# A change to a kernel

A Trainium2 kernel in raw Bass. Each change is traced through the code before it is run; then its result is given, and at the end why.

## The inputs

From the reference program:

~~~python
D_MODEL = 2048
BATCH = 1
SEQ = 512
DEPTH = 1
D_INNER = D_MODEL
GLA_WIDTH = D_INNER // 2
GLA_HEADS = 4
GLA_HEAD_V = GLA_WIDTH // GLA_HEADS
GLA_HEAD_K = GLA_HEAD_V // 2
GLA_KEY_WIDTH = GLA_HEADS * GLA_HEAD_K
GLA_LOWRANK = 16
GLA_TAU = 16.0
HGRN_WIDTH = D_INNER - GLA_WIDTH
HGRN_EXPAND = 128
HGRN_HEADS = HGRN_WIDTH // HGRN_EXPAND
HGRN_HEAD_V = HGRN_WIDTH // HGRN_HEADS
CHUNK = 64
EPS = 1e-6
SPLIT_SIZES = (GLA_KEY_WIDTH, GLA_KEY_WIDTH, GLA_WIDTH, GLA_WIDTH, GLA_LOWRANK,
               HGRN_WIDTH, HGRN_WIDTH, HGRN_WIDTH, HGRN_WIDTH)
D_PROJ = sum(SPLIT_SIZES)
kernel_name = "hymba_gla_hgrn2_parallel_layer"
_drawn_inputs = setup_inputs
def setup_inputs(seed: int = 0) -> dict:
    key = jax.random.key(seed)
    ks = jax.random.split(key, 12)
    f32 = jnp.float32
    x = jax.random.normal(ks[0], (BATCH, SEQ, D_MODEL), f32)
    norm_w = 1.0 + 0.02 * jax.random.normal(ks[1], (DEPTH, D_MODEL), f32)
    w_in = jax.random.normal(ks[2], (DEPTH, D_MODEL, D_PROJ), f32) * D_MODEL ** -0.5
    gla_w_up = jax.random.normal(ks[3], (DEPTH, GLA_LOWRANK, GLA_KEY_WIDTH), f32) * GLA_LOWRANK ** -0.5
    gla_b_up = 0.1 * jax.random.normal(ks[4], (DEPTH, GLA_KEY_WIDTH), f32)
    gla_norm_w = 1.0 + 0.02 * jax.random.normal(ks[5], (DEPTH, GLA_WIDTH), f32)
    hgrn_lb_logits = 0.5 * jax.random.normal(ks[6], (DEPTH + 1, HGRN_WIDTH), f32)
    hgrn_norm_w = 1.0 + 0.02 * jax.random.normal(ks[7], (DEPTH, HGRN_WIDTH), f32)
    w_out = jax.random.normal(ks[8], (DEPTH, D_INNER, D_MODEL), f32) * D_INNER ** -0.5
    final_norm_w = 1.0 + 0.02 * jax.random.normal(ks[9], (D_MODEL,), f32)
    return {"x": x, "norm_w": norm_w, "w_in": w_in, "gla_w_up": gla_w_up,
            "gla_b_up": gla_b_up, "gla_norm_w": gla_norm_w,
            "hgrn_lb_logits": hgrn_lb_logits, "hgrn_norm_w": hgrn_norm_w,
            "w_out": w_out, "final_norm_w": final_norm_w}
def setup_inputs(seed=0):
    import zlib
    import numpy as np
    out = dict(_drawn_inputs(seed))
    spreads = {}
    factors = {'gla_b_up': 3.589, 'gla_norm_w': 7.445, 'hgrn_norm_w': 7.912, 'final_norm_w': 2.786}
    for name, (base, spread) in spreads.items():
        noise = np.random.default_rng([zlib.crc32(name.encode()), seed]).standard_normal(out[name].shape)
        drawn = base * np.exp(spread * noise) if base else spread * noise
        out[name] = __import__('jax').numpy.asarray(drawn.astype(out[name].dtype))
    for name, factor in factors.items():
        out[name] = (out[name] * factor).astype(out[name].dtype)
    return out
~~~

## The kernel

This version passes the check below. Parts that the changes do not touch are left out, as marked.

~~~python
from contextlib import ExitStack
import concourse.bass as bass
from concourse import mybir
ALU = mybir.AluOpType
ACT = mybir.ActivationFunctionType
F32 = mybir.dt.float32
F32R = mybir.dt.float32r
U8 = mybir.dt.uint8
P = 128
T = 512
D = 2048
NT = T // P
KT = D // P
GLA_H, HG_H = 4, 8
LOWRANK = 16
TAU = 16.0
EPS = 1e-6
SCALE = float(P) ** -0.5
GW = 512
PK = 2
NP = KT // PK
RAW, SPL = 2, 4
LEAD = 3
C_GQ, C_GK, C_GV, C_GG = 0, 512, 1024, 2048
C_LR = 3072
# ... lines 26 to 35 stand in the diff
NL, PACKED = 5, 4
NEAR = 4
# ... lines 38 to 40 left out
NB, BW = 4, P // 4
# ... lines 42 to 45 left out
LN_SHIFT = 2
# ... lines 47 to 54 left out
HT = T // 2
# ... lines 56 to 58 left out
PRODUCTS = [("Z", "A11"), ("W", "A12"), ("X", "A11"), ("Y", "S1"), ("X", "S2"), ("W", "A22"), ("Y", "S4"), ("X", "S3"),
# ... lines 60 to 66 left out
WEIGHTS = [(1, "B11"), (0, "B21"), (0, "B11"), (0, "X1"), (0, "X2"), (0, "X4"), (0, "B22"), (0, "X3"),
# ... lines 68 to 72 left out
NPROD = len(PRODUCTS)
QP = 4
# ... lines 75 to 80 left out
    def __init__(self, eng, sem, i=0, per=0):
        self.eng, self.sem, self.i, self.per, self.n = eng, sem, i, per, 0
# ... lines 83 to 87 left out
def hymba_kernel(nc, x, norm_w, w_in, gla_w_up, gla_b_up, gla_norm_w, lb_logits, hgrn_norm_w, w_out,
                 final_norm_w, out):
    with ExitStack() as ctx:
        place = {}
# ... lines 92 to 96 left out
        def sem(name):
            return ctx.enter_context(nc.semaphore(name))
        h_hi = sb("h_hi", [P, KT, T], F32R)
        h_lo = sb("h_lo", [P, KT, T], F32R)
        raw = sb("raw", [P, RAW, PK, GW])
        w_hi = sb("w_hi", [P, SPL, PK, GW], F32R)
        w_lo = sb("w_lo", [P, SPL, PK, GW], F32R)
        feat = sb("feat", [P, 24, T])
        val = sb("val", [P, NT, 1024])
# ... lines 106 to 127 left out
        ident = sb("ident", [P, P])
# ... lines 129 to 133 left out
        cst = sb("cst", [P, 4])
        rsum = sb("rsum", [P, NT])
        rs = sb("rs", [P, 4 * NT])
# ... lines 137 to 150 left out
        vst_h = [nc.alloc_sbuf_tensor_at(f"vst_h{i}", [P, NT, P], F32, offset=place["val"] + i * T * 4)
                 for i in range(2)]
        sq_first = nc.alloc_sbuf_tensor_at("sq_first", [P, T], F32, offset=place["val"] + 2 * T * 4)
        kl.append(nc.alloc_sbuf_tensor_at("kl2", [P, T], F32, offset=place["val"] + 3 * T * 4))
        main = [ps(f"main{c}") for c in range(4)]
        sc = [ps("sc0"), ps("sc1")]
        po = ps("po")
# ... lines 158 to 165 stand in the diff
        junk = feat[:, 20:24, :].rearrange("p a n -> p (a n)")
        lr_raw = bcum[:, 0:KT * LOWRANK].rearrange("p (k r) -> p k r", k=KT)
        wup = ex[1]
        lr3 = sq_lo
# ... lines 170 to 177 left out
        def d_operand(name, n):
            ks, ts = slice(n * PK, (n + 1) * PK), slice(0, HT)
# ... lines 180 to 202 left out
        def stationary(name, k, a):
            ts, late = slice(a * P, (a + 1) * P), slice(HT + a * P, HT + (a + 1) * P)
            if name in ("S1", "S2", "S4"):
                j = ("S1", "S2", "S4").index(name)
                return s_hi[:, j, k, ts], s_lo[:, j, k, ts]
# ... lines 208 to 214 stand in the diff
        up_in = sem("up_in")
        raw_in = [sem(f"raw_in{s}") for s in range(RAW)]
        x2_in = [sem(f"x2_in{t}") for t in range(NT)]
        chain_in = [sem(f"chain_in{q}") for q in range(QP)]
# ... lines 219 to 230 left out
        cst_ok, ones_ok, onesr_ok = sem("cst_ok"), sem("ones_ok"), sem("onesr_ok")
        a_step, v_step, p_step = sem("a_step"), sem("v_step"), sem("p_step")
        lb_arg, z_ok, k_ok, y_fn, ysum, yrt = (sem(n) for n in ("lb_arg", "z_ok", "k_ok", "y_fn", "ysum", "yrt"))
        mid_ok, ln_ok, s_step, norm_ok = sem("mid_ok"), sem("ln_ok"), sem("s_step"), sem("norm_ok")
# ... lines 235 to 241 stand in the diff
        lrw_hi, lrw_ok, lr_ps, lr_ok = sem("lrw_hi"), sem("lrw_ok"), sem("lr_ps"), sem("lr_ok")
        lr_hi = sem("lr_hi")
        z_ps, z_abs = sem("z_ps"), sem("z_abs")
        hi_ok, lo_ok, piece_done = sem("hi_ok"), sem("lo_ok"), sem("piece_done")
        full = sem("full")
        free = [sem(f"free{c}") for c in range(4)]
# ... lines 248 to 254 stand in the diff
        lvl_ok, sc_ps, sc_ok = sem("lvl_ok"), sem("sc_ps"), sem("sc_ok")
# ... lines 256 to 294 left out
        def _(sp):
            def group(src, col, G, pieces=range(NP)):
                for p in pieces:
# ... lines 298 to 300 left out
                    if not (isinstance(n, int) and n < 2 * RAW):
                        early = RAW if isinstance(n, int) and n < 3 * RAW else 0
                        sp.wait_ge(lo_ok, n - last - early + 1)
                    rows = src[p * PK * P:(p + 1) * PK * P, bass.ds(col, GW)]
                    if isinstance(n, int) and RAW <= n < 2 * RAW:
                        sp.dma_start(first_raw[:, s, :, :], rows.rearrange("(k p) n -> p k n", p=P)).then_inc(
# ... lines 307 to 325 stand in the diff
            group(w_in, C_GK, G_A + 1)
            for d in range(ND):
                idx, q = d // QP, d % QP
                name = D_PRODUCTS[idx][2]
                if idx == 0:
                    sp.wait_ge(lo_ok, D_N + d - RAW + 1)
                    sp.dma_start(raw[:, q % RAW, :, :], weight_piece(2, name, q)).then_inc(raw_in[q % RAW], 16)
# ... lines 333 to 379 left out
        def _(pool):
            n = [0]
            def step(ins):
                n[0] += 1
                ins.then_inc(p_step, 1)
                pool.wait_ge(p_step, n[0])
# ... lines 386 to 417 left out
            pool.sem_inc(consts, 1)
            paced = [1]
# ... lines 420 to 431 stand in the diff
                    pool.wait_ge(w_copied[pair * len(XS) + j], 16 * QP)
                    if source in XS:
                        pool.wait_ge(w_added[pair * len(XS) + XS.index(source)], 16 * QP)
                    for q in range(QP):
                        pace()
                        pool.dma_start(w_sum[pair, j, q], weight_piece(pair, source, q), accum_op=ALU.add,
                                       max_dma_last_dim=4 * PK * GW).then_inc(
                            w_added[pair * len(XS) + j], 16)
        @block.tensor
        def _(pe):
            def products(p, c, tokens_stationary):
# ... lines 443 to 470 left out
                def f():
                    pe.wait_ge(kd_ok, at["H"] + 1)
                    for c in range(3):
                        mm = pe.transpose(st[:, c * P:(c + 1) * P], kd[:, c * P:(c + 1) * P], ident[:, :])
                    mm.then_inc(kT_ps, 1)
                return f
            def head_tasks(at):
# ... lines 478 to 539 left out
                if "T" in at:
                    todo.setdefault(at["T"], []).append(transposes_of(at))
                for l in range(NL):
                    todo.setdefault(at["L"][l], []).append(level(l))
                for xx in range(nx):
                    todo.setdefault(at["U"][xx], []).append(update(xx))
# ... lines 546 to 581 stand in the diff
                mm.then_inc(lr_ps, 1)
            def parameters():
                pe.wait_ge(par_in, 64)
                pe.transpose(po[:, 0:R_END], prow[0:R_END, 0:P], ident[0:R_END, 0:R_END]).then_inc(par_ps, 1)
            def decay_inputs():
                pe.wait_ge(lr_ok, 1)
# ... lines 588 to 615 stand in the diff
                hi, lo = d_operand(name, q)
                for kk in range(PK):
                    for a in range(2):
                        ts = slice(a * P, (a + 1) * P)
                        for j, (left, right) in enumerate(((hi[:, kk, ts], w_hi[:, q, kk, :]),
                                                           (hi[:, kk, ts], w_lo[:, q, kk, :]),
                                                           (lo[:, kk, ts], w_hi[:, q, kk, :]))):
                            mm = pe.matmul(d_banks[bank][a][:, :], left, right,
# ... lines 624 to 653 left out
            def hg_pair(m, more=True):
                todo = {}
                for u in range(2):
# ... lines 657 to 660 left out
                    todo = both(todo, head_tasks(hg_at(m, u) | dict(L=[z + 4, z + 4, z + 4, y + 9, y + 9], U=[z + 4],
                                                                    O=[y + 11], M=y + 14)))
# ... lines 663 to 702 left out
        def _(act):
            step = Steps(act, a_step)
            def split(G, p):
# ... lines 706 to 709 left out
                first = isinstance(G, int) and RAW <= G * NP + q < 2 * RAW
                if first:
                    act.wait_ge(first_in[q % RAW], 16)
                elif isinstance(G, int) and G * NP + q < RAW:
                    act.wait_ge(raw_in[q % RAW], 16)
                else:
# ... lines 716 to 723 stand in the diff
                        split(G, p)
                    for f in tasks.get(p, ()):
                        f()
                for c in range(4):
                    wait_bank(act, G, c)
                    take(c)
                for f in tasks.get("end", ()):
                    f()
            def head(at, q_tile):
# ... lines 733 to 742 left out
                def values():
                    for xx in range(nx):
                        to = vst[xx] if nx == 2 else vst_h[slot]
                        act.dma_start(to[:, :, :], vd[bass.ds(at["R"] + xx, 1), :, :, :].rearrange(
                            "o p c n -> p (o c) n")).then_inc(values_in(at)[xx if nx == 2 else slot], 16)
# ... lines 748 to 753 left out
                    def f():
                        e(N_ARG[l], ex[EXL[l]][:, :], ex[EXL[l]][:, :])
# ... lines 756 to 788 left out
                def rstd():
                    act.wait_ge(ms_ps, H + 1)
                    act.activation(po[:, :], po[:, :], ACT.Ln, bias=cst[:, 0:1],
                                   scale=2.0 ** -LN_SHIFT / (P * nx)).then_inc(ln_ok, 1)
                    act.wait_ge(ln_ok, H + 1)
                    act.activation(po[:, :], po[:, :], ACT.Exp, bias=cst[:, 1:2], scale=-0.5).then_inc(rstd_ok, 1)
                return dict(decay=decay, early=early, values=values, level=level, quads=quads, keys=keys, far=far, take=take, rstd=rstd)
# ... lines 796 to 844 stand in the diff
            def bounds():
                act.wait_ge(lb_arg, 1)
                step(act.activation(lbt[:, :], lbt[:, :], ACT.Exp))
# ... lines 848 to 857 stand in the diff
                for h, bank in enumerate(side):
# ... lines 859 to 866 left out
            def store(tile, scale=1.0, func=ACT.Copy):
                def f(c):
                    act.activation(feat[:, tile(c), :], main[c][:, :], func, scale=scale).then_inc(free[c], 1)
                return f
            def values_out(half, c):
                def f():
                    act.wait_ge(free[c], G_V + half + 1)
                    act.dma_start(vd[4 * half:4 * half + 4, :, c, :].rearrange("x p n -> p x n"),
# ... lines 875 to 883 stand in the diff
                        act.wait_ge(v_out, 128)
                    act.wait_ge(d_summed, d_sum(name) + n + 1)
# ... lines 886 to 894 stand in the diff
                    for a in range(2):
                        act.dma_start(vd[8 + 4 * half:12 + 4 * half, :, tile + a, :].rearrange("x p n -> p x n"),
                                      feat[:, slot + a, :].rearrange("p (x n) -> p x n", x=4)).then_inc(hi_out, 16)
                return f
            def copies(pieces, slot, bank):
                def f():
                    act.wait_ge(piece_done, D_N + pieces)
                    for a in range(2):
                        mm = act.activation(feat[:, slot + a, :], d_banks[bank][a][:, :], ACT.Copy)
                    mm.then_inc(d_copied, 1)
# ... lines 905 to 975 left out
                def f():
                    if name[0] == "S":
                        act.wait_ge(sum_ok, sum_count(name, b))
                    else:
                        for c in range(4):
                            act.wait_ge(free[c], G_E + {"A11": 0, "A12": 2, "A22": 2}[name] + b + 1)
                    value, hi, _ = operand(name, b)
                    act.activation(hi, value, ACT.Copy).then_inc(op_hi, 1)
# ... lines 984 to 999 left out
                def f():
                    act.wait_ge(taken, need + 1)
                    step(act.activation(fjunk[:, 0:cols.stop - cols.start], y[t][:, cols], ACT.Square,
                                        accum_out=rs[:, 4 * t + j:4 * t + j + 1]))
                    act.sem_inc(yss, 1)
# ... lines 1005 to 1024 left out
                def f():
                    last = rs[:, 4 * t + 2:4 * t + 3]
                    act.wait_ge(y_pre, j + 1)
                    step(act.activation(last, last, ACT.Sqrt, bias=rsum[:, t:t + 1], scale=1.0 / D))
                    act.sem_inc(yrt, 1)
                return f
            def scaled(t, j):
                def f():
                    act.wait_ge(y_fn, j + 1)
                    act.activation(y[t][:, p0], y[t][:, p0], ACT.Copy,
                                   scale=rs[:, 4 * t + 2:4 * t + 3]).then_inc(y_left, 1)
# ... lines 1036 to 1055 left out
        def _(dve):
            step = Steps(dve, v_step)
            def split(G, p):
                q = p + LEAD
                if isinstance(G, int) and G * NP + q >= G_END * NP:
# ... lines 1061 to 1069 stand in the diff
                        split(G, p)
                    for f in tasks.get(p, ()):
                        f()
                for c in range(4):
                    wait_bank(dve, G, c)
# ... lines 1075 to 1079 left out
            def head(at, q_tile, k_tile, g_tile):
# ... lines 1081 to 1218 left out
                def norm():
                    dve.wait_ge(rstd_ok, H + 1)
                    for xx in range(nx):
                        o = feat[:, q_tile + xx, :]
                        dve.scalar_tensor_tensor(out=o, in0=o, scalar=par[:, bass.ds(at["R"] + (R_GNW + xx), 1)],
                                                 in1=po[:, :], op0=ALU.mult, op1=ALU.mult).then_inc(norm_ok, 1)
                def of(f):
                    return lambda l: lambda: f(l)
                return dict(quads=quad_scale, args=args, ends=ends, early=early, norm=norm, states=states, cut=cut, arg=of(arg),
                            scale=of(scale), scores=of(scores))
            for j, v in enumerate((EPS * 2.0 ** -LN_SHIFT, -0.5 * LN_SHIFT * LN2, EPS, 1.0)):
                step(dve.memset(cst[:, j:j + 1], v))
# ... lines 1231 to 1289 stand in the diff
            step(dve.tensor_tensor(lb[:, :], l0, l1, ALU.max))
            step(dve.tensor_tensor(lbt[:, 0:HG_H], l0, lb[:, :], ALU.subtract))
            step(dve.tensor_tensor(lbt[:, HG_H:2 * HG_H], l1, lb[:, :], ALU.subtract))
            dve.sem_inc(lb_arg, 1)
# ... lines 1294 to 1301 left out
            def decays():
                for h, bank in enumerate(side):
# ... lines 1304 to 1306 left out
                    g = feat[:, T_GA + h, :]
                    step(dve.tensor_tensor(g, gdec[:, :], ex[2 + h % 2][:, :], ALU.subtract))
                    dve.sem_inc(z_ok, 1)
# ... lines 1310 to 1324 stand in the diff
                        dve.wait_ge(d_summed, d_sum(name) + n)
                    step(dve.tensor_tensor(d_t, ah, bh, sign))
                    step(dve.tensor_tensor(d_u, al, bl, sign))
                    dve.tensor_tensor(d_v[n % 2], d_t, d_u, ALU.add).then_inc(d_summed, 1)
                return f
            def d_cut(name, n):
                def f():
                    if name == "S3" and n == 0:
                        dve.wait_ge(v_out, 128)
                    dve.wait_ge(d_high, d_sum(name) + n + 1)
                    hi, lo = d_operand(name, n)
                    dve.tensor_tensor(lo, d_v[n % 2], hi, ALU.subtract).then_inc(d_low, 1)
                return f
# ... lines 1338 to 1345 stand in the diff
                    dve.wait_ge(d_copied, copied)
                    for slot, bank, sign in outs:
                        for a in range(2):
                            o = feat[:, slot + a, :]
                            mm = dve.tensor_tensor(o, o, d_banks[bank][a][:, :], sign)
                    mm.then_inc(d_out, 1)
# ... lines 1352 to 1414 left out
                def f(c):
                    dve.wait_ge(gate_ok, e * 4 + (c + 1))
                    dve.wait_ge(norm_ok, e * 4 + (c + 1) if isinstance(e, int) else 10)
                    o = feat[:, e * 4 + c, :]
                    dve.tensor_tensor(o, o, main[c][:, :], ALU.mult).then_inc(free[c], 1)
# ... lines 1420 to 1424 left out
                def f():
                    value, hi, lo = operand(name, b)
                    dve.wait_ge(op_hi, op_count(name, b))
                    dve.tensor_tensor(lo, value, hi, ALU.subtract).then_inc(op_lo, 1)
# ... lines 1429 to 1479 left out
                def f():
                    dve.wait_ge(fn_in, 16)
                    dve.wait_ge(yss, n)
                    step(dve.tensor_tensor(y[t][:, cols], y[t][:, cols], fnb[:, cols], ALU.mult))
                return f
            def pre(t, n):
                def f():
                    dve.wait_ge(yss, n)
                    a = rs[:, 4 * t:4 * t + 1]
                    if t < 2:
                        step(dve.tensor_tensor(a, a, rs[:, 4 * t + 1:4 * t + 2], ALU.add))
                    step(dve.tensor_scalar(rsum[:, t:t + 1], a, 1.0 / D, EPS, ALU.mult, ALU.add))
                    if t != 1:
                        dve.sem_inc(y_pre, 1)
# ... lines 1494 to 1500 left out
                def f():
                    dve.wait_ge(ysum, j + 1)
                    step(dve.tensor_tensor(y[t][:, cols], y[t][:, cols], fnb[:, cols], ALU.mult))
                return f
            def inverse(t, j):
                def f():
                    last = rs[:, 4 * t + 2:4 * t + 3]
                    dve.wait_ge(yrt, j + 1)
                    step(dve.reciprocal(last, last))
                    dve.sem_inc(y_fn, 1)
                return f
            def scaled(t):
                def f():
                    by = rs[:, 4 * t + 2:4 * t + 3]
                    if t < 2:
                        dve.tensor_scalar(y[t][:, pq], y_w[:, t, :], by, None, ALU.mult)
                        dve.tensor_scalar(y[t][:, p2], y[t][:, p2], by, None, ALU.mult).then_inc(yn, 1)
                    else:
                        dve.tensor_scalar(y[t][:, p1], y[t][:, p1], by, None, ALU.mult).then_inc(yn, 1)
# ... lines 1520 to 1578 left out
~~~

## The check

Each version is built for the chip and then run in the instruction-level simulator with its race detector on. The run must end, and the outputs must be finite and agree with the reference within bounds. A version can fail by a data race, a semaphore race, a deadlock, NaN or inf, wrong values, a read of memory that it has not written, or a refusal by the build. The simulator fills memory that was never written with NaN and refuses most reads of bytes that still belong to an earlier tile.

## Change 1, to the kernel above

~~~diff
--- before.py
+++ after.py
@@ -26,10 +26,8 @@
 C_HQ, C_HF, C_HI, C_HG = 3088, 4112, 5136, 6160
 G_V, G_A, G_C, G_E, G_F, G_END = 0, 2, 4, 8, 12, 16
 HP = NP // 2
-TURNED = [(0, 0), (1, 0), (0, 1), (2, 0), (3, 0), (1, 1), (2, 1), (3, 1)]
-NORMALISED = [(0, 0), (1, 0), (0, 1), (2, 0), (1, 1), (3, 0), (2, 1), (3, 1)]
 def turned(t, j):
-    return 2 * TURNED.index((t, j // 2)) + j % 2 + 1
+    return NT * j + t + 1
 LNEXP = "natural_log_exp_and_others"
 QUAD = 4
 LV = {3: 16, 4: 32, 5: 64}
@@ -158,8 +156,11 @@
         st = ps("st")
         side = [sc[0], sc[1], po, st]
         xin = feat[:, 0:16, :].rearrange("p (t a) n -> p t (a n)", t=NT)
-        nwb = feat[:, 16:20, :].rearrange("p a n -> p (a n)")
-        nrow = val[0:1, 0:2, :].rearrange("p a n -> p (a n)")
+        row = feat[:, 16, :]
+        diag = feat[:, 17, :]
+        lr_tmp = feat[0:2 * LOWRANK, 18, :]
+        nwp = feat[:, 19, 0:KT]
+        nw16 = feat[0:KT, 19, P:2 * P]
         first_raw = val[:, 2:4, :].rearrange("p s (k n) -> p s k n", k=PK)
         ones = kd[:, 0:P]
         sq_hi = lrw.rearrange("p k r -> p (k r)")
@@ -208,7 +209,10 @@
             kt = k + KT // 2 if name in ("A12", "A22") else k
             ts = late if name in ("A22", "S3") else ts
             return h_hi[:, kt, ts], h_lo[:, kt, ts]
-        x_in = [sem(f"x_in{t}") for t in range(NT)]
+        x_first, x_second, x_in = ([sem(f"x_{n}{t}") for t in range(NT)] for n in ("first", "second", "in"))
+        row_in, row_ps, row_ok = sem("row_in"), sem("row_ps"), sem("row_ok")
+        lr_wt, lr_tok = sem("lr_wt"), sem("lr_tok")
+        hx_ok, hs_ok, hr_hi, h_ok = sem("hx_ok"), sem("hs_ok"), sem("hr_hi"), sem("h_ok")
         nw_in = sem("nw_in")
         par_in = sem("par_in")
         lr_in = sem("lr_in")
@@ -235,7 +239,6 @@
         sc_seen, qe_ok, far_ok = sem("sc_seen"), sem("qe_ok"), sem("far_ok")
         quad_ok = sem("quad_ok")
         xss = sem("xss")
-        xn_ok = sem("xn_ok")
         xt_ps, xt_hi, xt_lo = sem("xt_ps"), sem("xt_hi"), sem("xt_lo")
         par_ps = sem("par_ps")
         lb_e = sem("lb_e")
@@ -248,7 +251,6 @@
         g_ok = sem("g_ok")
         gate_ok = sem("gate_ok")
         nb_ps, nb_ok = sem("nb_ps"), sem("nb_ok")
-        x_left, xq_ok = [sem(f"x_left{t}") for t in range(2)], sem("xq_ok")
         first_in = [sem(f"first_in{s}") for s in range(RAW)]
         arg_ok, exp_ok, kd_ok = sem("arg_ok"), sem("exp_ok"), sem("kd_ok")
         kT_ps, kT_ok = sem("kT_ps"), sem("kT_ok")
@@ -307,19 +309,19 @@
                             first_in[s], 16)
                         continue
                     sp.dma_start(raw[:, s, :, :], rows.rearrange("(k p) n -> p k n", p=P)).then_inc(raw_in[s], 16)
-            sp.dma_start(nrow, norm_w.rearrange("(o n) -> o n", o=1)).then_inc(nw_in, 16)
-            def x_tile(t):
-                sp.dma_start(xin[:, t, :], x[t * P:(t + 1) * P, :]).then_inc(x_in[t], 16)
-            def x_halves(t):
-                for a in range(2):
-                    h = slice(a * D // 2, (a + 1) * D // 2)
-                    sp.dma_start(xin[:, t, h], x[t * P:(t + 1) * P, h]).then_inc((x_left[t], x_in[t])[a], 16)
-            x_halves(0)
-            group(w_in, C_GV, G_V, range(0, 3))
-            x_halves(1)
-            group(w_in, C_GV, G_V, range(3, 4))
-            x_tile(2)
-            x_tile(3)
+            sp.dma_start(nw16, norm_w.rearrange("(k p) -> k p", p=P)).then_inc(nw_in, 16)
+            def x_columns(t, q, n, ready):
+                cols = slice(q * GW, (q + n) * GW)
+                sp.dma_start(xin[:, t, cols], x[t * P:(t + 1) * P, cols]).then_inc(ready[t], 16)
+            x_columns(0, 0, 1, x_first)
+            group(w_in, C_GV, G_V, range(0, 2))
+            for t in range(1, NT):
+                x_columns(t, 0, 1, x_first)
+            group(w_in, C_GV, G_V, range(2, 4))
+            for t in range(NT):
+                x_columns(t, 1, 1, x_second)
+            for t in range(NT):
+                x_columns(t, 2, 2, x_in)
             group(w_in, C_GV, G_V, range(4, NP))
             group(w_in, C_GV + GW, G_V + 1)
             group(w_in, C_GQ, G_A)
@@ -420,12 +422,20 @@
             def pace():
                 pool.wait_ge(piece_done, paced[0])
                 paced[0] += 1
+            def unsplit(p):
+                ks = slice(p * PK, (p + 1) * PK)
+                if p == 0:
+                    pool.wait_ge(xt_lo, KT)
+                    pool.wait_ge(xss, NT)
+                pool.tensor_tensor(feat[:, ks, :], h_hi[:, ks, :], h_lo[:, ks, :], ALU.add).then_inc(hx_ok, 1)
             for pair in (2, 0, 1):
                 if pair == 0:
                     paced[0] = D_N + ND
                 for j, (name, source) in enumerate(COPIED):
                     for q in range(QP):
                         pace()
+                        if pair == 2 and NP <= QP * j + q < 2 * NP:
+                            unsplit(QP * j + q - NP)
                         pool.dma_start(w_sum[pair, j, q], weight_piece(pair, source, q)).then_inc(
                             w_copied[pair * len(XS) + j], 16)
                 for j, (name, source) in enumerate(ADDED):
@@ -546,36 +556,41 @@
                     todo.setdefault(at["O"][xx], []).append(outputs(xx))
                 todo.setdefault(at["M"], []).append(meansq)
                 return todo
-            pe.wait_ge(ones_ok, 1)
-            pe.wait_ge(nw_in, 16)
-            for j in range(4):
-                pe.matmul(main[j][:, :], ones[0:1, :], nrow[:, j * 512:(j + 1) * 512], start=True,
-                          stop=True).then_inc(nb_ps, 1)
             pe.wait_ge(consts, 1)
-            def transposes(t, half):
-                for j in (2 * half, 2 * half + 1):
-                    if t == 0 and j == 0:
-                        pe.wait_ge(xq_ok, 1)
-                    else:
-                        pe.wait_ge(xn_ok, NORMALISED.index((t, half)) + 1)
-                    if t:
-                        pe.wait_ge(xt_lo, turned(t - 1, j))
-                    for k in range(4 * j, 4 * j + 4):
-                        mm = pe.transpose(side[j][:, (k % 4) * P:(k % 4 + 1) * P], xin[:, t, k * P:(k + 1) * P],
-                                          ident[:, :])
-                    mm.then_inc(xt_ps, 1)
-            def opening(c, pieces):
-                for p in pieces:
-                    if p == 0:
-                        pe.wait_ge(nb_ok, c + 1)
-                    pe.wait_ge(lo_ok, p + 1)
-                    pe.wait_ge(xt_lo, turned(c, p // 2))
-                    products(p, c, True)
+            def transposes(t, j):
+                n = turned(t, j)
+                bank = side[(n - 1) % 3]
+                pe.wait_ge((x_first, x_second, x_in, x_in)[j][t], 16)
+                if n > 3:
+                    pe.wait_ge(xt_lo, n - 3)
+                for k in range(4 * j, 4 * j + 4):
+                    mm = pe.transpose(bank[:, (k % 4) * P:(k % 4 + 1) * P], xin[:, t, k * P:(k + 1) * P], ident[:, :])
+                mm.then_inc(xt_ps, 1)
+            def opening(t, p):
+                pe.wait_ge(lo_ok, p + 1)
+                pe.wait_ge(xt_lo, turned(t, p // 2))
+                products(p, t, True)
+            def first_products():
+                ts = slice(0, P)
+                pe.wait_ge(xt_hi, 1)
+                pe.wait_ge(hi_ok, 1)
+                for kk in range(PK):
+                    pe.matmul(main[0][:, :], h_hi[:, kk, ts], w_hi[:, 0, kk, :], start=(kk == 0), stop=False)
+                pe.wait_ge(lo_ok, 1)
+                for kk in range(PK):
+                    pe.matmul(main[0][:, :], h_hi[:, kk, ts], w_lo[:, 0, kk, :], start=False, stop=False)
+                pe.wait_ge(xt_lo, 1)
+                for kk in range(PK):
+                    pe.matmul(main[0][:, :], h_lo[:, kk, ts], w_hi[:, 0, kk, :], start=False, stop=False)
+            def rstd_rows():
+                pe.wait_ge(row_in, 1)
+                pe.matmul(st[:, :], ones, diag, start=True, stop=True).then_inc(row_ps, 1)
             def filler(n):
                 for _ in range(n):
                     pe.matmul(po[:, 0:P], ident[:, :], ident[:, :], start=True, stop=True)
             def low_rank():
                 pe.wait_ge(lrw_ok, 1)
+                pe.wait_ge(row_ok, 1)
                 for k in range(KT):
                     pe.matmul(st[0:2 * LOWRANK, :], lrw[:, k, :], h_hi[:, k, :], start=(k == 0), stop=False)
                     mm = pe.matmul(st[0:2 * LOWRANK, :], lrw[:, k, :], h_lo[:, k, :], start=False, stop=(k == KT - 1))
@@ -588,28 +603,31 @@
                 for h, bank in enumerate(side):
                     pe.matmul(bank[:, :], wup3[0:6 * LOWRANK, h * P:(h + 1) * P], lr3[0:6 * LOWRANK, :],
                               start=True, stop=True).then_inc(z_ps, 1)
+            filler(2)
+            pe.wait_ge(nw_in, 16)
+            pe.transpose(st[:, 0:KT], nw16, ident[0:KT, 0:KT]).then_inc(nb_ps, 1)
+            filler(3)
             transposes(0, 0)
-            filler(2)
-            opening(0, (0, 1, 2))
-            transposes(1, 0)
-            opening(0, (3,))
-            opening(1, (0, 1))
-            transposes(0, 1)
-            opening(1, (2,))
-            transposes(2, 0)
-            opening(1, (3,))
-            opening(2, (0, 1))
-            transposes(3, 0)
-            transposes(1, 1)
-            opening(2, (2, 3))
-            transposes(2, 1)
-            opening(3, (0, 1))
-            transposes(3, 1)
-            opening(3, (2, 3))
-            pe.wait_ge(xt_lo, KT)
-            group(0, True, {31: [parameters]}, range(HP, NP))
+            filler(3)
+            for n in range(KT):
+                t, j = n % NT, n // NT
+                if n == 0:
+                    first_products()
+                else:
+                    opening(t, 2 * j)
+                for m in ((1, 2) if n == 0 else (n + 2,)):
+                    if m < KT:
+                        transposes(m % NT, m // NT)
+                    if m == 1:
+                        opening(t, 1)
+                if n:
+                    opening(t, 2 * j + 1)
+                if n == 9:
+                    rstd_rows()
+            pe.wait_ge(nb_ok, 1)
+            parameters()
             group(1, True, {8: [low_rank], 16: [decay_inputs]})
-            group(G_A, False)
+            group(G_A, False, before=lambda p: pe.wait_ge(h_ok, p + 1))
             group(G_A + 1, False)
             def d_piece(idx, q):
                 bank, name, _ = D_PRODUCTS[idx]
@@ -716,8 +734,14 @@
                     act.wait_ge(raw_in[q % RAW], G * (NP // RAW * 16) + extra + 16 * (q // RAW))
                 if not (isinstance(G, int) and G * NP + q < SPL):
                     act.wait_ge(piece_done, first_piece(G) + (q - SPL + 1))
-                act.activation(w_hi[:, q % SPL, :, :], (first_raw if first else raw)[:, q % RAW, :, :],
-                               ACT.Copy).then_inc(hi_ok, 1)
+                src = (first_raw if first else raw)[:, q % RAW, :, :]
+                if isinstance(G, int) and G * NP + q < 2 * NP:
+                    for kk in range(PK):
+                        k = (q % NP) * PK + kk
+                        mm = act.activation(w_hi[:, q % SPL, kk, :], src[:, kk, :], ACT.Copy, scale=nwp[:, k:k + 1])
+                    mm.then_inc(hi_ok, 1)
+                    return
+                act.activation(w_hi[:, q % SPL, :, :], src, ACT.Copy).then_inc(hi_ok, 1)
             def group(G, tasks, take, first=0):
                 for p in range(NP):
                     if p >= first:
@@ -796,49 +820,51 @@
             act.preload_act_table_set("sqrt_and_others")
             act.wait_ge(cst_ok, 1)
             def squares(t):
-                act.wait_ge(x_in[t], 16)
+                for ready in (x_first, x_second, x_in):
+                    act.wait_ge(ready[t], 16)
                 step(act.activation(junk, xin[:, t, :], ACT.Square, accum_out=rs[:, t:t + 1]))
                 step(act.activation(rs[:, t:t + 1], rs[:, t:t + 1], ACT.Sqrt, bias=cst[:, 2:3], scale=1.0 / D))
                 act.sem_inc(xss, 1)
-            def highs(t, js=range(4)):
-                for j in js:
-                    act.wait_ge(xt_ps, turned(t, j))
-                    act.activation(h_hi[:, 4 * j:4 * j + 4, t * P:(t + 1) * P],
-                                   side[j][:, :].rearrange("p (a n) -> p a n", a=4), ACT.Copy).then_inc(xt_hi, 1)
-            def half_squares(t):
-                part, whole = rs[:, 4 + t:5 + t], rs[:, t:t + 1]
-                act.wait_ge(x_left[t], 16)
-                step(act.activation(junk[:, 0:D // 2], xin[:, t, 0:D // 2], ACT.Square, accum_out=part))
-                step(act.activation(part, part, ACT.Identity, bias=cst[:, 2:3], scale=1.0 / D))
-                act.wait_ge(x_in[t], 16)
-                step(act.activation(junk[:, 0:D // 2], xin[:, t, D // 2:], ACT.Square, accum_out=whole))
-                step(act.activation(whole, whole, ACT.Sqrt, bias=part, scale=1.0 / D))
-                act.sem_inc(xss, 1)
-            half_squares(0)
+            def highs(t, j):
+                n = turned(t, j)
+                act.wait_ge(xt_ps, n)
+                act.activation(h_hi[:, 4 * j:4 * j + 4, t * P:(t + 1) * P],
+                               side[(n - 1) % 3][:, :].rearrange("p (a n) -> p a n", a=4), ACT.Copy).then_inc(xt_hi, 1)
+            highs(0, 0)
+            act.wait_ge(nb_ok, 1)
             split(0, -3)
             split(0, -2)
-            highs(0, [0, 1])
+            highs(1, 0)
             split(0, -1)
-            half_squares(1)
+            highs(2, 0)
             split(0, 0)
-            highs(1, [0, 1])
+            highs(3, 0)
+            highs(0, 1)
+            squares(0)
+            highs(1, 1)
+            squares(1)
+            highs(2, 1)
+            split(0, 1)
             squares(2)
+            highs(3, 1)
+            split(0, 2)
             squares(3)
+            highs(0, 2)
             act.dma_start(lr_raw, w_in[:, C_LR:C_LR + LOWRANK].rearrange("(k p) r -> p k r", p=P)).then_inc(lr_in, 16)
-            highs(0, [2, 3])
-            highs(2, [0, 1])
+            highs(1, 2)
+            highs(2, 2)
             for a in range(2):
                 act.dma_start(wup[a * LOWRANK:(a + 1) * LOWRANK, :], gla_w_up).then_inc(up_in, 16)
-            highs(3, [0, 1])
-            highs(1, [2, 3])
-            highs(2, [2, 3])
+            split(0, 3)
+            highs(3, 2)
+            split(0, 4)
+            for t in range(NT):
+                highs(t, 3)
             act.dma_start(prow[R_LOG:R_BUP, 0:P], lb_logits).then_inc(par_in, 16)
             act.dma_start(prow[R_BUP:R_GNW, 0:P], gla_b_up).then_inc(par_in, 16)
             act.dma_start(prow[R_GNW:R_HNW, 0:P], gla_norm_w).then_inc(par_in, 16)
             act.dma_start(prow[R_HNW:R_END, 0:P], hgrn_norm_w).then_inc(par_in, 16)
-            split(0, 1)
-            highs(3, [2, 3])
-            act.wait_ge(lr_in, 16)
+            act.wait_ge(lr_wt, 1)
             step(act.activation(lrw[:, :, 0:LOWRANK], lr_raw, ACT.Copy))
             act.sem_inc(lrw_hi, 1)
             act.preload_act_table_set(LNEXP)
@@ -848,10 +874,10 @@
                 act.sem_inc(lb_e, 1)
             def low_rank():
                 n = 2 * LOWRANK
-                act.wait_ge(lr_ps, 1)
+                act.wait_ge(lr_tok, 1)
                 act.wait_ge(up_in, 32)
-                act.activation(lr3[0:n, :], st[0:n, :], ACT.Copy)
-                act.activation(lr3[2 * n:3 * n, :], st[0:n, :], ACT.Copy)
+                act.activation(lr3[0:n, :], lr_tmp, ACT.Copy)
+                act.activation(lr3[2 * n:3 * n, :], lr_tmp, ACT.Copy)
                 act.activation(wup3[n:2 * n, :], wup[0:n, :], ACT.Copy)
                 act.activation(wup3[0:n, :], wup[0:n, :], ACT.Copy).then_inc(lr_hi, 1)
             def decays():
@@ -875,9 +901,18 @@
                                   val[:, c, half * GW:(half + 1) * GW].rearrange("p (x n) -> p x n", x=4)).then_inc(
                         v_out, 16)
                 return f
-            group(0, {}, lambda c: None, 2)
+            def scaled_high(p):
+                def f():
+                    act.wait_ge(hs_ok, p + 1)
+                    act.wait_ge(piece_done, NP + max(p + 1, 3))
+                    act.wait_ge(lr_ps, 1)
+                    ks = slice(p * PK, (p + 1) * PK)
+                    act.activation(h_hi[:, ks, :], feat[:, ks, :], ACT.Copy).then_inc(hr_hi, 1)
+                return f
+            group(0, {}, lambda c: None, 5)
             group(1, {0: [bounds], 1: [values_out(0, 0)], 2: [values_out(0, 1)], 3: [low_rank, values_out(0, 2)],
-                      4: [values_out(0, 3)], 5: [decays]}, lambda c: None)
+                      4: [values_out(0, 3), scaled_high(0)], 5: [decays, scaled_high(1)], 6: [scaled_high(2)],
+                      7: [scaled_high(3)]}, lambda c: None)
             def sum_high(name, n):
                 def f():
                     if name == "S3" and n == 0:
@@ -886,9 +921,10 @@
                     act.activation(d_operand(name, n)[0], d_v[n % 2], ACT.Copy).then_inc(d_high, 1)
                 return f
             built = [(name, n) for name in ("S1", "S2", "S3") for n in range(4)]
-            group(G_A, {p: [values_out(1, c) for c in range(4) if c == p - 1] + [sum_high(*b) for b in built[:p][-1:]]
-                        for p in range(NP)}, store(lambda c: 2 * c, SCALE))
-            group(G_A + 1, {p: [sum_high(*built[7 + p])] for p in range(5)}, store(lambda c: 2 * c + 1))
+            group(G_A, {p: [scaled_high(4 + p)] * (p < 4) + [values_out(1, c) for c in range(4) if c == p - 1]
+                        + [sum_high(*b) for b in built[:max(p - 2, 0)][-1:]] for p in range(NP)},
+                  store(lambda c: 2 * c, SCALE))
+            group(G_A + 1, {p: [sum_high(*built[5 + p])] for p in range(7)}, store(lambda c: 2 * c + 1))
             def hi_tiles(need, slot, half, tile):
                 def f():
                     act.wait_ge(d_out, need)
@@ -1061,9 +1097,16 @@
                     return
                 dve.wait_ge(hi_ok, first_piece(G) + (q + 1))
                 first = isinstance(G, int) and RAW <= G * NP + q < 2 * RAW
-                dve.tensor_tensor(w_lo[:, q % SPL, :, :], (first_raw if first else raw)[:, q % RAW, :, :],
-                                  w_hi[:, q % SPL, :, :],
-                                  ALU.subtract).then_inc(lo_ok, 1)
+                src = (first_raw if first else raw)[:, q % RAW, :, :]
+                if isinstance(G, int) and G * NP + q < 2 * NP:
+                    for kk in range(PK):
+                        k = (q % NP) * PK + kk
+                        mm = dve.scalar_tensor_tensor(out=w_lo[:, q % SPL, kk, :], in0=src[:, kk, :],
+                                                      scalar=nwp[:, k:k + 1], in1=w_hi[:, q % SPL, kk, :],
+                                                      op0=ALU.mult, op1=ALU.subtract)
+                    mm.then_inc(lo_ok, 1)
+                    return
+                dve.tensor_tensor(w_lo[:, q % SPL, :, :], src, w_hi[:, q % SPL, :, :], ALU.subtract).then_inc(lo_ok, 1)
             def group(G, tasks, take, first=0, last=NP):
                 for p in range(NP):
                     if first <= p < last:
@@ -1231,59 +1274,59 @@
             dve.sem_inc(cst_ok, 1)
             dve.wait_ge(ones_ok, 1)
             dve.tensor_copy(ones_r[:, :], ones).then_inc(onesr_ok, 1)
-            def normalise(t, half, cols=slice(0, D // 2)):
-                h = slice(half * D // 2 + cols.start, half * D // 2 + cols.stop)
-                if half == 0 and cols.start == 0:
-                    dve.wait_ge(xss, t + 1)
-                    step(dve.reciprocal(rs[:, t:t + 1], rs[:, t:t + 1]))
-                dve.scalar_tensor_tensor(out=xin[:, t, h], in0=xin[:, t, h], scalar=rs[:, t:t + 1], in1=nwb[:, h],
-                                         op0=ALU.mult, op1=ALU.mult).then_inc(
-                                             xn_ok if cols.stop == D // 2 else xq_ok, 1)
-            def lows(t, js=range(4)):
-                for j in js:
-                    dve.wait_ge(xt_hi, turned(t, j))
-                    h = (slice(None), slice(4 * j, 4 * j + 4), slice(t * P, (t + 1) * P))
-                    dve.tensor_tensor(h_lo[h], side[j][:, :].rearrange("p (a n) -> p a n", a=4), h_hi[h],
-                                      ALU.subtract).then_inc(xt_lo, 1)
-            def norm_row(j):
-                dve.wait_ge(nb_ps, j + 1)
-                dve.tensor_copy(nwb[:, j * 512:(j + 1) * 512], main[j][:, :]).then_inc(nb_ok, 1)
-            for j in range(3):
-                norm_row(j)
-            dve.wait_ge(nb_ok, 2)
-            normalise(0, 0, slice(0, 512))
-            normalise(0, 0, slice(512, D // 2))
+            def lows(t, j):
+                n = turned(t, j)
+                dve.wait_ge(xt_hi, n)
+                h = (slice(None), slice(4 * j, 4 * j + 4), slice(t * P, (t + 1) * P))
+                dve.tensor_tensor(h_lo[h], side[(n - 1) % 3][:, :].rearrange("p (a n) -> p a n", a=4), h_hi[h],
+                                  ALU.subtract).then_inc(xt_lo, 1)
+            dve.wait_ge(nb_ps, 1)
+            step(dve.tensor_copy(nwp, st[:, 0:KT]))
+            dve.sem_inc(nb_ok, 1)
+            lows(0, 0)
             split(0, -3)
-            lows(0, [0])
             split(0, -2)
-            lows(0, [1])
+            lows(1, 0)
             split(0, -1)
-            norm_row(3)
-            normalise(1, 0)
+            lows(2, 0)
             split(0, 0)
-            lows(1, [0, 1])
-            dve.wait_ge(nb_ok, 4)
-            normalise(0, 1)
-            normalise(2, 0)
-            normalise(1, 1)
-            lows(0, [2, 3])
-            lows(2, [0, 1])
-            normalise(3, 0)
-            normalise(2, 1)
-            normalise(3, 1)
-            lows(3, [0, 1])
-            lows(1, [2, 3])
-            lows(2, [2, 3])
+            lows(3, 0)
+            for t in range(3):
+                lows(t, 1)
             split(0, 1)
-            lows(3, [2, 3])
+            lows(3, 1)
+            split(0, 2)
+            lows(0, 2)
+            dve.wait_ge(xss, NT)
+            step(dve.reciprocal(rs[:, 0:NT], rs[:, 0:NT]))
+            step(dve.tensor_tensor(diag.rearrange("p (t n) -> p t n", t=NT),
+                                   ident.rearrange("p (o n) -> p o n", o=1).to_broadcast([P, NT, P]),
+                                   rs[:, 0:NT].rearrange("p (t o) -> p t o", o=1).to_broadcast([P, NT, P]), ALU.mult))
+            dve.sem_inc(row_in, 1)
+            lows(1, 2)
+            lows(2, 2)
+            split(0, 3)
+            lows(3, 2)
+            split(0, 4)
+            lows(0, 3)
+            dve.wait_ge(row_ps, 1)
+            step(dve.tensor_copy(row, st[:, :]))
+            dve.sem_inc(row_ok, 1)
+            for t in range(1, NT):
+                lows(t, 3)
+            dve.wait_ge(lr_in, 16)
+            step(dve.tensor_tensor(lr_raw, lr_raw, nwp.rearrange("p (k o) -> p k o", o=1).to_broadcast([P, KT, LOWRANK]),
+                                   ALU.mult))
+            dve.sem_inc(lr_wt, 1)
             dve.wait_ge(lrw_hi, 1)
             step(dve.tensor_tensor(lrw[:, :, LOWRANK:], lr_raw, lrw[:, :, 0:LOWRANK], ALU.subtract))
             dve.sem_inc(lrw_ok, 1)
             def values(half):
                 def f(c):
-                    dve.tensor_copy(val[:, c, bass.ds(half * GW, GW)], main[c][:, :]).then_inc(free[c], 1)
-                return f
-            group(0, {}, values(0), 2, NP - 1)
+                    dve.tensor_scalar(val[:, c, half * GW:(half + 1) * GW], main[c][:, :], rs[:, c:c + 1], None,
+                                      ALU.mult).then_inc(free[c], 1)
+                return f
+            group(0, {}, values(0), 5, NP - 1)
             dve.wait_ge(par_ps, 1)
             step(dve.tensor_copy(par[:, :], po[:, 0:R_END]))
             l0, l1 = par[:, 0:HG_H], par[:, HG_H:2 * HG_H]
@@ -1310,15 +1353,38 @@
                     step(dve.tensor_scalar(g, g, 1.0 / TAU, G_MIN, ALU.mult, ALU.max))
             def low_rank():
                 n = 2 * LOWRANK
+                dve.wait_ge(lr_ps, 1)
+                dve.wait_ge(row_ok, 1)
+                step(dve.tensor_tensor(lr_tmp, st[0:n, :], row[0:n, :], ALU.mult))
+                dve.sem_inc(lr_tok, 1)
                 dve.wait_ge(lr_hi, 1)
-                dve.tensor_tensor(lr3[n:2 * n, :], st[0:n, :], lr3[0:n, :], ALU.subtract)
+                dve.tensor_tensor(lr3[n:2 * n, :], lr_tmp, lr3[0:n, :], ALU.subtract)
                 dve.tensor_tensor(wup3[2 * n:3 * n, :], wup[0:n, :], wup3[0:n, :], ALU.subtract).then_inc(lr_ok, 1)
-            group(1, {3: [low_rank], 5: [decays]}, values(1))
+            def scale_tokens(p):
+                def f():
+                    dve.wait_ge(hx_ok, p + 1)
+                    for k in range(p * PK, (p + 1) * PK):
+                        mm = dve.scalar_tensor_tensor(out=feat[:, k, :], in0=feat[:, k, :], scalar=nwp[:, k:k + 1],
+                                                      in1=row, op0=ALU.mult, op1=ALU.mult)
+                    mm.then_inc(hs_ok, 1)
+                return f
+            def scaled_low(p):
+                def f():
+                    dve.wait_ge(hr_hi, p + 1)
+                    ks = slice(p * PK, (p + 1) * PK)
+                    dve.tensor_tensor(h_lo[:, ks, :], feat[:, ks, :], h_hi[:, ks, :], ALU.subtract).then_inc(h_ok, 1)
+                return f
+            group(1, {3: [low_rank, scale_tokens(0)], 4: [scale_tokens(1), scaled_low(0)],
+                      5: [decays, scale_tokens(2), scaled_low(1)], 6: [scale_tokens(3), scaled_low(2)],
+                      7: [scale_tokens(4), scaled_low(3)]}, values(1))
             def d_build(name, n):
                 def f():
                     plus, minus = D_SUMS[name]
                     if plus[0] == "S":
                         dve.wait_ge(d_low, d_sum(plus) + n + 1)
+                    else:
+                        dve.wait_ge(h_ok, QP + n + 1)
+                        dve.wait_ge(hs_ok, NP)
                     (ah, al), (bh, bl) = d_operand(plus, n), d_operand(minus, n)
                     sign = ALU.add if name == "S4" else ALU.subtract
                     if d_sum(name) + n:
@@ -1338,8 +1404,10 @@
             built = [(name, n) for name in ("S1", "S2", "S3") for n in range(4)]
             def d_steps(p):
                 return ([d_cut(*built[p - 2])] if p >= 2 else []) + [d_build(*b) for b in built[p:p + 1]]
-            group(G_A, {p: d_steps(p) for p in range(NP)}, lambda c: None)
-            group(G_A + 1, {p: d_steps(NP + p) for p in range(6)}, lambda c: None)
+            def rescale_steps(p):
+                return [scale_tokens(5 + p)] * (p < 3) + [scaled_low(4 + p)] * (p < 4)
+            group(G_A, {p: rescale_steps(p) + (d_steps(p - 2) if p >= 2 else []) for p in range(NP)}, lambda c: None)
+            group(G_A + 1, {p: d_steps(6 + p) for p in range(NP)}, lambda c: None)
             def d_take(pieces, copied, outs):
                 def f():
                     dve.wait_ge(piece_done, D_N + pieces)
~~~

### Trace

1. The hunks, in order.
- `turned(t, j)` becomes `NT*j+t+1`; `TURNED` and `NORMALISED` go.
- `nwb` and `nrow` go. New views: `row`=feat[16], `diag`=feat[17], `lr_tmp`=feat[0:32,18], `nwp`=feat[19,0:16], `nw16`=feat[0:16,19,128:256].
- New semaphores `x_first/second`, `row_in/ps/ok`, `lr_wt`, `lr_tok`, `hx_ok`, `hs_ok`, `hr_hi`, `h_ok`; `xn_ok`, `x_left`, `xq_ok` go.
- SP loads `nw16` and x by column blocks.
- Pool gains `unsplit`, which writes feat[0:16] from `h_hi`, `h_lo`.
- PE: transposes rotate over side[0..2]; `first_products`, `rstd_rows` into `st`; `group(0,...)` is replaced by a loop; `group(G_A)` gets `before`.
- ACT: `split` scales by `nwp`; new opening order; `low_rank` reads `lr_tmp`; `scaled_high`; `sum_high` is shifted.
- DVE: the same for `split`; `diag`, `row`, `lr_raw` scaling, scaled `values`, `scale_tokens`, `scaled_low`, new waits in `d_build`.

2. Transpose banks. Transpose n uses side[(n-1)%3] and waits `xt_lo >= n-3` for n>3. n=4 reuses side[0] after low 1; n=16 uses side[0] after low 13. `lows` waits `xt_hi >= n`, `highs` waits `xt_ps >= n`. PE issues m=0..15, so n=1..16. ACT's and DVE's orders (0,0),(1,0),(2,0),(3,0),(0,1)…(3,3) also give 1..16. PE, ACT and DVE take each bank in turn.

3. `po` is side[2], used by n=3,6,…,15. The fillers precede n=3 on PE, and the Trainium skill (PSUM) states that matmuls complete in program order. Can `parameters` overwrite `po` under low 15? At loop n=14, `opening(2,6)` waits `xt_lo >= turned(2,3)=15`, and `parameters` follows the loop. That wait closes it.

4. `st`. The nw16 transpose raises `nb_ps`; DVE copies to `nwp` under `step`. `rstd_rows` waits `row_in`, raised later on DVE. DVE reads `st` after `row_ps` and raises `row_ok`, which PE's `low_rank` awaits. DVE's read after `lr_ps` precedes `lr_ok`, which `decay_inputs` awaits before writing the side banks. The chain holds throughout.

5. Weight slots. `opening(t,p)` reads piece p in slot p%4. ACT's `split(0,1)` writes q=4 into slot 0 after `piece_done >= 1`. PE reads piece 0 at n=0..3 (t=0..3) and piece 1 up to n=3. If the increment came with c=0, slot 0 would be overwritten early; `first_products` raises nothing, which fits an increment on c=3. The body of `products` is left out, so this rests there.

6. Deadlock in the opening? ACT's `split(0,1)` follows highs n=7; PE issues transpose 7 at loop n=4, after pieces 0 and 1 finished at n=3. `split(0,2)` needs 2, also met. `split(0,3)` needs 3, and `split(0,4)` 4, both from loop n=7. `rstd_rows` at n=9 needs `row_in`, after lows n=9 and `xss=4`; `squares(3)` precedes `highs(0,2)` on ACT and needs only DMAs and `split(0,2)`. DVE's `row_ps` wait follows lows n=13; PE reaches that transpose at loop n=10, after `rstd_rows`. On SP, pieces 0..3 skip the `lo_ok` wait, so all x loads issue before piece 4's wait. No cycle appears.

7. Who writes `ones` before `rstd_rows`? PE's `ones_ok` wait is removed. DVE waits `ones_ok` before everything that leads to `row_in`, so the order is carried through DVE. `ones` is `kd[:, 0:P]`, and later `kd` writes lie in omitted lines.

8. `unsplit` overwrites feat[0:16], which is `xin`. p=0 waits `xt_lo >= 16` (all transposes have read) and `xss >= 4` (all squares done). Later calls follow those waits on Pool's queue and touch disjoint k slices. Pacing: index QP*j+q=8+p waits `piece_done >= 9+p`, provided `paced` has not advanced earlier and `COPIED` has four entries (omitted). GpSimd operands are all SBUF. The float32r inputs match what `d_build` reads on DVE; the Trainium skill does not say more for Pool.

9. The rescale chain for slice p: `hx_ok` → `scale_tokens` → `hs_ok` → `scaled_high` → `hr_hi` → `scaled_low` → `h_ok`. Pool's read of `h_hi` precedes ACT's write through `hs_ok`. PE's group 1 reads slice p in piece p; `scaled_high` waits `piece_done >= 8+max(p+1,3)` and `lr_ps`, so the piece and `low_rank` have read both halves. For p=7 that is 16, the end of group 1. `scale_tokens` reads `row` after DVE's own `step`, and `nwp` likewise.

10. Cycle test in group 1. Splits at (1,p) produce global piece 11+p. ACT at p=4 splits piece 15, then `scaled_high(0)` needs `piece_done >= 11`, `lr_ps` and `hs_ok >= 1`. At p=7 `scaled_high(3)` needs 12. DVE at (1,7) runs `scale_tokens(4)`, needing Pool's 13; pieces up to 15 are split by then. At (G_A,2) `scale_tokens(7)` needs 16. `scaled_high(4)` at (G_A,0) needs `hs_ok >= 5`, given at DVE (1,7). PE's `before` at p waits `h_ok >= p+1`; `scaled_low(4+p)` sits at DVE (G_A,p), four pieces ahead. ACT's split at (G_A,1), piece 20, needs 17 done, hence `h_ok >= 1`, long met. Nothing waits backwards.

11. `built` schedule. DVE runs `d_steps(0..5)` at G_A p=2..7 and `d_steps(6..13)` in G_A+1: builds 0..11, cuts 0..11. ACT's `built[:p-2][-1:]` gives 0..4 at p=3..7, then 5..11. `d_cut(0)` sits at DVE p=4 and `sum_high(0)` at ACT p=3. The counts agree at twelve.

12. Where do `d_t`, `d_u`, `d_v` and `s_hi` live? Those lines are left out. If they alias feat[0:16], `hs_ok >= 8` and `h_ok >= 5+n` only partly cover it: `scaled_low(7)` at p=3 reads feat[14:16] after build 0 at p=2. `nwp` and `row` are last read by `scale_tokens(7)`, which the `hs_ok >= NP` wait completes; `lr_tmp` is finished by `lr_ok`. The form of the wait suits an alias on feat[16:20]. `T_GA` is also unprinted; `decays` writes those tiles during group 1, safe only outside feat[0:20].

13. ACT's `store` writes feat[0,2,4,6] and [1,3,5,7] after the banks of G_A fill. PE's last piece waited `h_ok >= 8`, so all staging reads are complete. `values` reads `rs[:,0:4]` after the stepped reciprocal. Writes of `val[:,2:4]` over `first_raw` follow DVE's splits through PE's full banks.

14. Values. Groups 0, 1 (q<16) use raw x, weights times `nwp`, and `rs[:,c]` per token partition. `ones.T @ diag` gives rstd[t*128+n] on every partition. Low rank uses `lr_raw*nwp` and `row`. Later groups use rescaled h and plain weights. `w_lo` is src·nw minus the rounded high part. `lr_tmp` and `lr3[0:n]` both start at partition 0. `start=(kk==0)` opens main[0] once. The algebra matches the removed normalisation.

15. `nb_ok` is raised once and awaited at 1 by ACT and PE; `row_ok`, `lr_ps` likewise have single increments. Each x semaphore has one DMA. Semaphores grow by about fourteen; the total cannot be formed.

16. No printed line shows a fault. The riskiest new access is `scaled_high` overwriting `h_hi` while PE runs group 1, closed by `act.wait_ge(piece_done, NP + max(p + 1, 3))` and `act.wait_ge(lr_ps, 1)`. The remaining risks, a race on unprinted aliases of `feat` or a refusal of `before=`, lie in omitted lines. The forecast is a pass.

Verdict before the run: it passes the check (chance of passing: 66 in 100).

### Result

The version passed the check. It also gave the right result on a Trainium2 chip.

## Why change 1 passed

A near version read memory that it had not written, or went out of bounds:

~~~text
RuntimeError: Attempt to read data for sbuf tensor h_hi_f_65 (id: 62) accessed memory that's potentially conflicting with
  - h_hi (line 92, 
~~~

From that version to this one:

~~~diff
--- before.py
+++ after.py
@@ -162,6 +162,4 @@
         nwp = feat[:, 19, 0:KT]
         nw16 = feat[0:KT, 19, P:2 * P]
-        h_hi_f = nc.alloc_sbuf_tensor_at("h_hi_f", [P, KT, T], F32, offset=place["h_hi"])
-        h_lo_f = nc.alloc_sbuf_tensor_at("h_lo_f", [P, KT, T], F32, offset=place["h_lo"])
         first_raw = val[:, 2:4, :].rearrange("p s (k n) -> p s k n", k=PK)
         ones = kd[:, 0:P]
@@ -430,5 +428,5 @@
                     pool.wait_ge(xt_lo, KT)
                     pool.wait_ge(xss, NT)
-                pool.tensor_tensor(feat[:, ks, :], h_hi_f[:, ks, :], h_lo_f[:, ks, :], ALU.add).then_inc(hx_ok, 1)
+                pool.tensor_tensor(feat[:, ks, :], h_hi[:, ks, :], h_lo[:, ks, :], ALU.add).then_inc(hx_ok, 1)
             for pair in (2, 0, 1):
                 if pair == 0:
@@ -1387,4 +1385,5 @@
                     else:
                         dve.wait_ge(h_ok, QP + n + 1)
+                        dve.wait_ge(hs_ok, NP)
                     (ah, al), (bh, bl) = d_operand(plus, n), d_operand(minus, n)
                     sign = ALU.add if name == "S4" else ALU.subtract
~~~

The most fragile new access is Pool's `unsplit`. It reads back the raw transposed x that ACT's `highs` wrote into `h_hi` and DVE's `lows` wrote into `h_lo`.

Order comes from `pool.wait_ge(xt_lo, KT)`. Low 16 waited for `xt_hi >= 16`, so all 16 highs and lows are complete. Ownership comes from the operands `h_hi[:, ks, :], h_lo[:, ks, :]`, the tensors that wrote those bytes.

The near version declared `h_hi_f` and `h_lo_f` as separate F32 tensors at `place["h_hi"]` and `place["h_lo"]` and read through them. No printed line writes under those names. The message names that pair: a read of `h_hi_f_65` conflicting with `h_hi`. The instruction is not named, but the diff removes both declarations and changes only the operands in `unsplit`, so `unsplit` is the only reader. The diff's third hunk, `dve.wait_ge(hs_ok, NP)` in `d_build`, does not touch that read, and the message says nothing of it.

The rule comes from the message and the check's statement: the simulator refuses most reads of bytes that still belong to another tensor. The passing kernel also places `vst_h` over `val`, but a DMA in ACT's `values` fills it under its own name.

The alias read had the same wait and addresses, so the refusal likely concerns the checker only (not run on a chip). The passing version was also right on a chip.

The trace in hindsight. Steps 8 to 10 decided it: the waits of `unsplit`, the rescale chain and the cycle test recount correctly. Step 8 checked engine and dtype for the Pool read but did not note that it uses the writers' tensor names, which is where the near version failed; step 16 ranked `scaled_high` riskiest instead.

Step 15, "Semaphores grow by about fourteen": 17 added, 4 removed, so 13.

Steps 5, 7, 8 (`COPIED`, `d_operand`) and 12 rested on left-out lines. The result settles that float32r inputs on Pool and `before=` build, and that the detector found no race on weight slots or the unprinted aliases of `feat`.

To carry over. When a change adds a read of an SBUF buffer through a second tensor made by `alloc_sbuf_tensor_at` (here only for another dtype), check that the bytes were last written under that tensor's name. Otherwise the simulator refuses most such reads, even when a wait orders them after the writes.
